# A change to a kernel

A Trainium2 kernel in raw Bass. Each change is traced through the code before it is run; then its result is given, and at the end why.

## The inputs

From the reference program:

~~~python
D_MODEL = 1024
BATCH = 1
SEQ = 512
DEPTH = 2
DEC_BATCH = 8
DEC_SEQ = 4
PAST_LEN = 4096
PAGE_SIZE = 128
MIX_WIDTH = D_MODEL
H_GLA = 4
DV_GLA = (MIX_WIDTH // 2) // H_GLA
DK_GLA = DV_GLA // 2
GATE_RANK = 16
GATE_TEMP = 16.0
H_RET = 4
DK_RET = (MIX_WIDTH // 2) // H_RET
DV_RET = DK_RET
D_FF = ((8 * D_MODEL // 3 + 127) // 128) * 128
CHUNK = 64
ROPE_BASE = 10000.0
EPS = 1e-6
PROJ_SIZES = (H_GLA * DK_GLA, H_GLA * DK_GLA, H_GLA * DV_GLA, H_GLA * DV_GLA, GATE_RANK,
              H_RET * DK_RET, H_RET * DK_RET, H_RET * DV_RET, H_RET * DV_RET)
PROJ_COLS = sum(PROJ_SIZES)
kernel_name = "hymba_gla_retnet_macaron_step"
_drawn_inputs = setup_inputs
def setup_inputs(seed: int = 0) -> dict:
    key = jax.random.key(seed)
    ks = jax.random.split(key, 16)
    f = jnp.float32
    nrm = lambda k, shape, s: jax.random.normal(k, shape, f) * s
    return {
        "x_prompt": nrm(ks[0], (BATCH, SEQ, D_MODEL), 1.0),
        "x_sample": nrm(ks[1], (DEC_BATCH, DEC_SEQ, D_MODEL), 1.0),
        "state_gla": nrm(ks[2], (DEPTH, DEC_BATCH, H_GLA, DK_GLA, DV_GLA), 2.0),
        "state_ret": nrm(ks[3], (DEPTH, DEC_BATCH, H_RET, DK_RET, DV_RET), 2.0),
        "norm_g": 1.0 + nrm(ks[4], (DEPTH, 6, D_MODEL), 0.05),
        "w1_gu": nrm(ks[5], (DEPTH, D_MODEL, 2 * D_FF), D_MODEL ** -0.5),
        "w1_down": nrm(ks[6], (DEPTH, D_FF, D_MODEL), D_FF ** -0.5),
        "w2_gu": nrm(ks[7], (DEPTH, D_MODEL, 2 * D_FF), D_MODEL ** -0.5),
        "w2_down": nrm(ks[8], (DEPTH, D_FF, D_MODEL), D_FF ** -0.5),
        "w_in": nrm(ks[9], (DEPTH, D_MODEL, PROJ_COLS), D_MODEL ** -0.5),
        "w_a2": nrm(ks[10], (DEPTH, GATE_RANK, H_GLA * DK_GLA), GATE_RANK ** -0.5),
        "b_a": nrm(ks[11], (DEPTH, H_GLA * DK_GLA), 0.1),
        "gn_gla": 1.0 + nrm(ks[12], (DEPTH, H_GLA * DV_GLA), 0.05),
        "gn_ret": 1.0 + nrm(ks[13], (DEPTH, H_RET * DV_RET), 0.05),
        "w_out": nrm(ks[14], (DEPTH, MIX_WIDTH, D_MODEL), MIX_WIDTH ** -0.5),
    }
def setup_inputs(seed=0):
    import zlib
    import numpy as np
    out = dict(_drawn_inputs(seed))
    spreads = {}
    factors = {}
    for name, (base, spread) in spreads.items():
        noise = np.random.default_rng([zlib.crc32(name.encode()), seed]).standard_normal(out[name].shape)
        drawn = base * np.exp(spread * noise) if base else spread * noise
        out[name] = __import__('jax').numpy.asarray(drawn.astype(out[name].dtype))
    for name, factor in factors.items():
        out[name] = (out[name] * factor).astype(out[name].dtype)
    return out
~~~

## The kernel

This version passes the check below. Parts that the changes do not touch are left out, as marked.

~~~python
from contextlib import ExitStack
import concourse.bass as bass
from concourse import mybir
F32 = mybir.dt.float32
F32R = mybir.dt.float32r
U8 = mybir.dt.uint8
ALU = mybir.AluOpType
ACT = mybir.ActivationFunctionType
AX = mybir.AxisListType
P = 128
EPS = 1e-6
LN_EXP = "natural_log_exp_and_others"
GATE_TEMP = 16.0
SPLIT_SLOTS = 4
UNITS = 4
UNIT_KT = 8
CH = 128
LEVELS = (64, 32, 16, 8, 4, 2, 1)
X_PARTS = 4
class Signal:
    def __init__(self, sem, per_layer):
        self.sem, self.per = sem, per_layer
    def at(self, l, i):
        return l * self.per + (i + 1)
def const_layout(HR, T, TS, NS):
    cols, at = {}, 0
# ... lines 27 to 32 left out
def trunk_kernel(nc, x_prompt, x_sample, state_gla, state_ret, norm_g, w1_gu, w1_down, w2_gu, w2_down,
                 w_in, w_a2, b_a, gn_gla, gn_ret, w_out, consts, masks,
                 y_prompt, y_sample, gla_p, ret_p, gla_s, ret_s, gammas):
    DEPTH, NS, HG, DKG, DV = state_gla.shape
    HR, DKR = state_ret.shape[2:4]
    TP, D = x_prompt.shape[1:]
    DS = x_sample.shape[1]
    TS = NS * DS
    T = TP + TS
    HALF = T // 2
    TA = 2 * CH
    TOK = (slice(0, TA), slice(TA, T))
    KD = D // P
    KP = KD // 2
    FF = w1_down.shape[1]
    KF = FF // P
    GR = w_a2.shape[1]
    NCH = TP // CH
    HA = HG + HR
    QT = HG * DKG // P
    NN = norm_g.shape[1]
    DOWN_KT = [(KF + UNITS - 1 - u) // UNITS for u in range(UNITS)]
    FULL_KT = [KD] * UNITS
    HELD_UNITS = (0, 1, 2)
    HELD = sum(DOWN_KT[u] for u in HELD_UNITS)
    cc, _ = const_layout(HR, T, TS, NS)
# ... lines 59 to 69 left out
    IN_GROUPS = (("qk_a", 0), ("q_r", RET_Q), ("k_r", RET_K), ("v_a", GLA_V), ("v_r", RET_V),
                 ("g_a", GLA_G), ("g_r", RET_G))
    NIN = 1 + UNITS * len(IN_GROUPS)
    UP_GROUPS, DOWN_GROUPS, OUT_GROUPS = KF // 2, KD, KD // UNITS
    UP = (0, UP_GROUPS + DOWN_GROUPS + len(IN_GROUPS) + OUT_GROUPS)
    DOWN = (UP[0] + UP_GROUPS, UP[1] + UP_GROUPS)
    WIN = DOWN[0] + DOWN_GROUPS
    WOUT = WIN + len(IN_GROUPS)
    GROUPS = DOWN[1] + DOWN_GROUPS
    NL = len(LEVELS)
# ... lines 80 to 88 left out
    ROT0 = 1 + UNITS
    V_LAST = 5 * UNITS
    G0 = V_LAST + 1
    S = NCH
    QUADS = P // TS
    KR, KG = HR * P, QT * P
    IN_ORDER = (1, 2, 3, 0) + tuple(range(4, NIN))
    IN_BANK = [6, 0, 2, 4] + [2 * (t % 2) for t in range(4, NIN)]
# ... lines 97 to 107 stand in the diff
            return ctx.enter_context(nc.sbuf_tensor(name, shape, dt))
        def sem(name):
            return ctx.enter_context(nc.semaphore(name))
        def sig(name, per_layer):
            return Signal(sem(name), per_layer)
        def overlay(*tensors):
            out = []
            with ExitStack() as place:
                for name, shape, dt in tensors:
                    out.append(place.enter_context(nc.sbuf_tensor(name, shape, dt)))
            return out
        x = sb("x", [P, KD, T])
        raw = sb("raw", [P, UNITS, UNIT_KT, P])
        w_hi = sb("w_hi", [P, SPLIT_SLOTS, UNIT_KT // 2, P], F32R)
        w_lo = sb("w_lo", [P, SPLIT_SLOTS, UNIT_KT // 2, P], F32R)
        cst = sb("cst", [P, consts.shape[1]])
# ... lines 124 to 135 left out
        _, held = overlay(("ahead_of_held", [P, KD * T], F32), ("held", [P, HELD, 2, P], F32R))
# ... lines 137 to 140 left out
        _, v_spread, k_spread = overlay(
# ... lines 142 to 160 left out
        v_tok, k_tok, a_ret, s_ret, o_tok, rms, v_ret_s = overlay(
            ("v_tok", [P, 2, HA, P], F32),
            ("k_tok", [P, HR * P + QT * P], F32),
            ("a_ret", [P, HR, CH], F32),
            ("s_ret", [P, 2, HR, DV], F32),
            ("o_tok", [P, HA, P], F32), ("rms", [P, 2, HA], F32), ("v_ret_s", [TS, HR, P], F32))
        v_rows, = overlay(("v_rows", [P, 2, HA, P], F32R))
        _, y_out, o_lo, o_hi = overlay(("ahead_of_v_t", [P, 7 * QT * T + QT * HALF], F32), ("y_out", [P, KD, T], F32),
# ... lines 169 to 175 stand in the diff
        QW = NS * TS
        q_gla_s = acc[:, 0:QT * QW].rearrange("p (q t) -> p q t", t=QW)
        q_ret_s = v_tok[:, 0].rearrange("p h v -> p (h v)")[:, 0:HR * QW].rearrange("p (h t) -> p h t", t=QW)
        def v_by_batch(i):
            return v_rows[:, (i + 1) % 2].rearrange("p h v -> p (h v)")[:, 0:NS * DV].rearrange("p (b v) -> p b v", b=NS)
        ps = ctx.enter_context(nc.psum_tensor("ps", [P, 8, 512], F32))
        ps_row = ps.rearrange("p b c -> p (b c)")
        def pair(i):
            at = 2 * i * 512 + 512 - TA
            return ps_row[:, at:at + T]
        def bank_part(bank, a):
            return ps[:, bank, 512 - TA:512] if a == 0 else ps[:, bank + 1, 0:T - TA]
        def c(name, parts=P):
            a, b = cc[name]
            return cst[0:parts, a:b]
        ident, ones, eps = c("ident"), c("ones"), c("eps")
# ... lines 192 to 199 left out
        raw_ready = [sem(f"raw_ready{i}") for i in range(UNITS)]
# ... lines 201 to 203 left out
        split_used = [sem(f"split_used{i}") for i in range(SPLIT_SLOTS)]
        x_turned = sem("x_turned")
        s_zeroed = sem("s_zeroed")
        w_a2_loaded, a_loaded = sem("w_a2_loaded"), sem("a_loaded")
# ... lines 208 to 213 stand in the diff
        acc_step = sig("acc_step", 3 * (KD - 2))
        post_sum, post_log, post_ready = sig("post_sum", 3 * 2), sig("post_log", 3 * 2), sig("post_ready", 3 * 2)
        x_ready = sig("x_ready", 3 * 2 * KP)
        y_scaled = sig("y_scaled", 3 * 2 * KP)
        gate_scaled, up_scaled = sig("gate_scaled", 2 * KF), sig("up_scaled", 2 * KF)
        gate_silu, h_prod = sig("gate_silu", 2 * KF), sig("h_prod", 2 * KF)
        hh_ready, h_ready = sig("hh_ready", 2 * KF), sig("h_ready", 2 * KF)
        in_read = sig("in_read", NIN)
        z_ready, z_abs, z_min = sig("z_ready", 1), sig("z_abs", 1), sig("z_min", 1)
        z_exp, z_ln, log_gate, b_ready = sig("z_exp", 1), sig("z_ln", 1), sig("log_gate", 1), sig("b_ready", 1)
        swapped, rot_parts, rotated = sig("swapped", 2 * HR), sig("rot_parts", 2 * HR), sig("rotated", 2 * HR)
        silu_done = sig("silu_done", HA)
        diff_ready, exp_ready, prod_ready = sig("diff_ready", NL + 1), sig("exp_ready", NL + 2), sig("prod_ready", NL + 2)
# ... lines 227 to 240 left out
        v_masked, s_delta, s_updated = sig("v_masked", HA), sig("s_delta", HA), sig("s_updated", HA)
# ... lines 242 to 251 left out
        def wait(eng, signal, l, i):
            eng.wait_ge(signal.sem, signal.at(l, i))
        def split_slot(u, half):
            return 2 * (u % 2) + half
        def half_units(kt):
            return (0, 0, (kt + 1) // 2), (1, (kt + 1) // 2, kt // 2)
        UNIT_ORDER = tuple((u, half) for u in range(UNITS) for half in range(2))
        PAIR_ORDER = ((0, 0), (1, 0), (0, 1), (1, 1)) + UNIT_ORDER[4:]
        def wait_unit(eng, g, u):
            eng.wait_ge(split_used[split_slot(u, 1)], 2 * g + (u // 2 + 2))
        def wait_in_tile(eng, l, t):
            wait_unit(eng, l * GROUPS + (WIN + (t - 1) // UNITS), (t - 1) % UNITS)
        def y_buf(q):
            return y_out if q == 1 else y
# ... lines 266 to 272 stand in the diff
            else:
                eng.wait_ge(x_ready.sem, X0 + (l * 3 + q - 1) * 2 * KP + a * KP + k // 2 + 1)
        def weight_place(u, half, k0, n, keep, third=False):
            if third:
                return w_third[:, k0:k0 + n, 0, :], w_third[:, k0:k0 + n, 1, :]
            if keep:
                at = sum(DOWN_KT[:u]) + k0
                return held[:, at:at + n, 0, :], held[:, at:at + n, 1, :]
            s = split_slot(u, half)
            return w_hi[:, s, 0:n, :], w_lo[:, s, 0:n, :]
# ... lines 283 to 291 left out
        def _(sp):
            sp.dma_start(cst[:, 0:cc["cos"][0]], consts[:, 0:cc["cos"][0]]).then_inc(loaded, 16)
# ... lines 294 to 297 left out
            def unit(g, u, rows, kt):
                sp.wait_ge(split_ready[split_slot(u, 1)], 2 * g + (u // 2 + 1))
                sp.sem_inc(units_issued, 1)
                sp.dma_start(raw[:, u, 0:kt, :], rows.rearrange("(k p) m -> p k m", p=P)).then_inc(raw_ready[u], 16)
            def k_parts(g, w, l, cols, kts):
                k0 = 0
# ... lines 304 to 338 left out
            sp.dma_start(y_sample.rearrange("b t d -> (b t) d"), y_tok[0:TS, NCH, :]).then_inc(stored, 16)
            sp.wait_ge(stored, 4 * 16)
        @block.gpsimd
        def _(pool):
# ... lines 343 to 345 left out
            def group(g, kts, order=UNIT_ORDER, keep=(), first=False):
                for i, (u, half) in enumerate(order):
                    _, k0, n = half_units(kts[u])[half]
                    hi, lo = weight_place(u, half, k0, n, u in keep, first and u == 2)
                    pool.wait_ge(hi_split, g * (2 * UNITS) + (i + 1))
                    pool.tensor_tensor(lo, raw[:, u, k0:k0 + n, :], hi.bitcast(F32), ALU.subtract)\
                        .then_inc(split_ready[split_slot(u, half)], 1)
# ... lines 353 to 358 left out
            def mask_queries(l):
                pool.wait_ge(tables_loaded, 16)
                wait(pool, o_ready, l, NCH - 2)
# ... lines 362 to 366 left out
                for n, src, dst in ((QT, q_dec, q_gla_s), (HR, q_r, q_ret_s)):
                    for b0, nb in ((0, NS - 1), (NS - 1, 1)):
                        t0, at, step_ = TP + b0 * DS, b0 * (TS + DS), (TS + DS if nb > 1 else DS)
# ... lines 370 to 395 left out
        def _(pe):
            for s in range(SPLIT_SLOTS):
                pe.sem_inc(split_used[s], 1)
            def wait_split(g, u, half):
                pe.wait_ge(split_ready[split_slot(u, half)], 2 * g + (u // 2 + 3))
            def products(wh, wl, hi, lo, kx, bank, start, stop, parts=(0, 1)):
                for n, (w, v) in enumerate(((wh, hi), (wh, lo), (wl, hi))):
                    for a in parts:
                        mm = pe.matmul(bank_part(bank, a), w, v[:, kx, TOK[a]], start=(start and n == 0),
                                       stop=(stop and n == 2))
                return mm
            def unit(g, u, kt, hi, lo, k0, bank, first, last, before_k=None, halves=(0, 1)):
                for half, h0, n in half_units(kt):
                    if half not in halves:
                        continue
                    s = split_slot(u, half)
                    wait_split(g, u, half)
                    for k in range(n):
                        if before_k:
                            before_k(k0 + h0 + k)
                        mm = products(w_hi[:, s, k, :], w_lo[:, s, k, :], hi, lo, k0 + h0 + k, bank, first and h0 + k == 0, last and h0 + k == kt - 1)
                    mm.then_inc(split_used[s], 1)
            def keep_clock_up(n):
                for _ in range(n):
                    pe.matmul(ps[:, 6, 0:2 * P], ones, cst[:, 0:2 * P], start=True, stop=True)
            def pre_stats(l, q):
                wait(pe, xsq_step, l, q * KP + KP - 1)
                for a in range(2):
                    mm = pe.matmul(bank_part(6, a), ones, x_sq[:, 0, TOK[a]], start=True, stop=True)
                mm.then_inc(pre_sum.sem, 1)
            def up_chunk(g, par):
                for j in range(2):
                    unit(g, 2 * par + j, KD, xs_hi, xs_lo, 0, 4 * par + 2 * j, True, True)
            def first_three(l, q, g0):
                for a in range(2):
                    for half, k0, n in half_units(KD):
# ... lines 432 to 434 left out
                        for k in range(n):
                            wait(pe, xs_ready, l, (q * 2 + a) * KD + k0 + k)
                            for j in range(2):
# ... lines 438 to 440 left out
                                if a == 1 and k == n - 1:
                                    mm.then_inc(split_used[s], 1)
                            if a == 0 and k0 + k == 1 and (l, q) in STATS_BEHIND:
                                post_stats(*STATS_BEHIND[l, q], 1)
                    for half, k0, n in half_units(KD):
                        if a == 0:
                            wait_split(g0, 2, half)
                        for k in range(n):
                            mm = products(w_third[:, k0 + k, 0, :], w_third[:, k0 + k, 1, :], xs_hi, xs_lo, k0 + k, 4,
                                          k0 + k == 0, k0 + k == KD - 1, parts=(a,))
                        if a == 1:
                            mm.then_inc(split_used[split_slot(2, half)], 1)
# ... lines 453 to 459 stand in the diff
                unit(g0, 3, KD, xs_hi, xs_lo, 0, 6, True, True)
                with pe.Fori(1, UP_GROUPS) as i:
                    for par in range(2):
# ... lines 463 to 465 left out
                def down_tile(m, par, before_k=None):
                    k0 = 0
                    for u in range(UNITS):
                        unit(l * GROUPS + DOWN[f] + m, u, DOWN_KT[u], h_hi, h_lo, k0, 2 * par, u == 0, u == UNITS - 1,
# ... lines 470 to 473 left out
                with pe.Fori(1, DOWN_GROUPS // 2 - 1) as i:
                    for par in range(2):
                        pe.wait_ge(y_read.sem, l * y_read.per + i * 2 + (2 * f * (KD + 1) + par - 1))
                        down_tile(i * 2 + par, par)
                wait(pe, y_read, l, 2 * f * (KD + 1) + KD - 4)
                down_tile(KD - 2, 0)
                wait(pe, y_read, l, 2 * f * (KD + 1) + KD - 3)
                last_down_tile(l, f)
            def last_down_tile(l, f):
                g = l * GROUPS + DOWN[f] + KD - 1
                starts = [sum(DOWN_KT[:u]) for u in range(UNITS)]
                for a, order in ((0, (0, 1, 2, 3)), (1, (3, 0, 1, 2))):
                    for u in order:
                        for half, h0, n in half_units(DOWN_KT[u]):
# ... lines 488 to 491 left out
                            for k in range(n):
# ... lines 493 to 495 left out
                                if k == n - 1 and a == (0 if u in HELD_UNITS else 1):
                                    mm.then_inc(split_used[s], 1)
# ... lines 498 to 503 left out
            def post_stats(l, q, a):
                wait(pe, acc_step, l, q * (KD - 2) + KD - 3)
                pe.matmul(bank_part(4, a), ones, acc[:, TOK[a]], start=True, stop=False)
                wait(pe, y_sq, l, q * (KD + 1) + KD - 1 + a)
                pe.matmul(bank_part(4, a), ones, sq[:, (KD - 1) % 2, TOK[a]], start=False, stop=True)\
                    .then_inc(post_sum.sem, 1)
# ... lines 510 to 523 left out
            def gate_logits(l):
                wait(pe, in_read, l, 3)
                pe.wait_ge(w_a2_loaded, l * 32 + 32)
                for q in range(QT):
                    for a in range(2):
                        mm = pe.matmul(bank_part(4 + 2 * q, a), w_a2_sb[:, q * P:(q + 1) * P],
                                       tmp[0:2 * GR, 0, TOK[a]], start=True, stop=True)
                mm.then_inc(z_ready.sem, 1)
            def level_scores(l, n):
                m = LEVELS[n]
                wait(pe, prod_ready, l, 2 + n)
                if n == 0:
                    wait(pe, z_min, l, 0)
                if n >= 2:
# ... lines 538 to 561 stand in the diff
            def turn(l, c_):
                t0, b0 = c_ * CH, BANK0[c_]
                if c_ == 0:
                    wait(pe, in_read, l, V_LAST)
                    wait(pe, rotated, l, 2 * HR - 1)
                    wait(pe, scores_taken, l, NL + 1)
                elif c_ == 1:
                    wait(pe, o_normed, l, 0)
                elif c_ == 2:
# ... lines 571 to 582 left out
            def turn_sample(l, part):
                b0 = BANK0[S]
                if part == 0:
                    wait(pe, rows_spread, l, 0)
                    wait(pe, o_normed, l, NCH - 2)
                else:
                    wait(pe, o_gated, l, NCH - 3)
# ... lines 590 to 594 left out
            def scores(l, c_):
                t0, n, b0 = c_ * CH, (TS if c_ == S else CH), BANK0[c_]
                if c_ == S:
                    b0 = BANK0[NCH - 1] + 1
                    wait(pe, state_ready, l, NCH - 1)
# ... lines 600 to 611 left out
                for h in range(HG):
                    q, p = h // 2, h % 2
                    at = (HR + q) * P + p * DKG
# ... lines 615 to 656 left out
            def out_sample(l, heads):
# ... lines 658 to 672 left out
                for b in range(NS):
                    for h in heads:
                        if h < HG:
                            rows = slice(h % 2 * DKG, (h % 2 + 1) * DKG)
                            queries, state = q_gla_s[rows, h // 2, b * TS:(b + 1) * TS], gla_state[rows, h // 2, b, :]
                        else:
                            queries, state = q_ret_s[:, h - HG, b * TS:(b + 1) * TS], ret_state[:, h - HG, b, :]
# ... lines 680 to 682 left out
            def sample_delta(l, i):
                h = UPDATE_ORDER[i]
                wait(pe, v_masked, l, i)
                if i == 0:
                    wait(pe, k_low, l, 0)
                if i >= 2:
                    wait(pe, s_updated, l, i - 2)
                else:
                    wait(pe, o_gated, l, S - 1)
                tile = HR + h // 2 if h < HG else h - HG
                keys = k_split[:, tile * P:(tile + 1) * P]
                for a in range(2):
                    mm = pe.matmul(ps[:, 2 * (i % 2) + a, :], keys,
                                   v_by_batch(i)[:, a * NS // 2:(a + 1) * NS // 2, :], start=True, stop=True)
                mm.then_inc(s_delta.sem, 1)
# ... lines 698 to 722 left out
            def first_out_pair(l):
                g = l * GROUPS + WOUT
                for half, k0, n in half_units(KD):
                    for j in range(2):
                        wait_split(g, j, half)
                    for k in range(n):
                        if k0 + k == BACK_S_AT:
                            back(l, S)
                        wait(pe, ol_ready, l, k0 + k)
                        for j in range(2):
                            s = split_slot(j, half)
                            products(w_hi[:, s, k, :], w_lo[:, s, k, :], o_hi, o_lo, k0 + k, 4 + 2 * j, k0 + k == 0,
                                     k0 + k == KD - 1, parts=(0,))
                for j in range(2):
                    for half, k0, n in half_units(KD):
                        s = split_slot(j, half)
                        for k in range(n):
                            wait(pe, ol_ready, l, 2 * HA + k0 + k)
                            mm = products(w_hi[:, s, k, :], w_lo[:, s, k, :], o_hi, o_lo, k0 + k, 4 + 2 * j, k0 + k == 0,
                                          k0 + k == KD - 1, parts=(1,))
# ... lines 743 to 759 stand in the diff
                mm = pe.transpose(ps[:, 4, d * TS:(d + 1) * TS], x_tok[0:TS, NCH, d * P:(d + 1) * P], ident[0:TS, 0:TS])
            mm.then_inc(x_turned, 1)
            for d in range(KD):
                if d % (KD // X_PARTS) == 0:
# ... lines 764 to 768 left out
                for c_ in range(NCH):
# ... lines 770 to 799 left out
            for a in range(2):
                if a:
                    wait(pe, post_log, DEPTH - 1, 5)
                else:
                    wait(pe, y_read, DEPTH - 1, 3 * (KD + 1) - 1)
                for d in range(KD):
                    wait_x(pe, DEPTH, 0, a, d)
# ... lines 807 to 816 left out
        def _(act):
# ... lines 818 to 827 left out
            def post_root(l, q, a):
                wait(act, post_sum, l, 2 * q + a)
                root(acc[:, TOK[a]], bank_part(4, a), 2 * q + a, post_log, post_ready, l)
            def split_high(g, u, kts, halves_of=(0, 1), keep=False, third=False):
                for half in halves_of:
                    if half == 0:
                        act.wait_ge(raw_ready[u], g * 16 + 16)
                    _, k0, n = half_units(kts[u])[half]
                    if not keep and not third:
                        act.wait_ge(split_used[split_slot(u, half)], 2 * g + (u // 2 + 1))
                    hi, _ = weight_place(u, half, k0, n, keep, third)
                    act.activation(hi, raw[:, u, k0:k0 + n, :], ACT.Copy).then_inc(hi_split, 1)
# ... lines 840 to 846 left out
            def pre_norm(l, q, first=0):
# ... lines 848 to 852 left out
                if l == 0 and q == 0:
                    act.dma_start(cst[:, cc["cos"][0]:], consts[:, cc["cos"][0]:]).then_inc(tables_loaded, 16)
# ... lines 855 to 871 left out
            def up_pair(l, f, i, next_kts):
                for par in range(2):
                    at = l * gate_scaled.per + i * 2 + (f * KF + par + 1)
                    act.wait_ge(gate_scaled.sem, at)
                    act.activation(tmp[:, 0, :], tmp[:, 0, :], ACT.Silu).then_inc(gate_silu.sem, 1)
                    act.wait_ge(h_prod.sem, at)
# ... lines 878 to 885 left out
            def first_units(l, q, units):
                if q == 2 and l == DEPTH - 1:
                    return
                g = first_group(l + q // 2, (q + 1) % 3)
                for u, half in units:
                    split_high(g, u, FULL_KT, (half,))
# ... lines 892 to 902 left out
            def evict(l, q, m, cols=slice(0, T)):
                tile = pair((2 if q == 1 else 0) + m % 2)[:, cols]
                if m >= 2:
                    wait(act, acc_step, l, q * (KD - 2) + max(m - 2, 1) - 1)
                act.activation(sq[:, m % 2, cols], tile, ACT.Square).then_inc(y_sq.sem, 1)
                act.activation(y_buf(q)[:, m, cols], tile, ACT.Copy, scale=post_gain(l, q, m))\
                    .then_inc(y_read.sem, 1)
            def post_norm(l, q, g0, last_unit, after_tile=None):
# ... lines 911 to 915 left out
                for m in range(KD - 1):
                    split_before(l, q, g0, m)
                    wait_unit(act, *last_unit(g0, m))
                    evict(l, q, m)
                    split_behind(l, q, g0, m)
# ... lines 921 to 934 stand in the diff
                evict(l, q, KD - 1, TOK[0])
                first_units(l, q, UNIT_ORDER[2:4])
                post_root(l, q, 0)
                last = q == 2 and l == DEPTH - 1
# ... lines 939 to 942 left out
                evict(l, q, KD - 1, TOK[1])
# ... lines 944 to 988 left out
            def take_sample(l, part):
                wait(act, turned, l, S + part)
                bank = ps[:, BANK0[S] + part, :].rearrange("p (h v) -> p h v", v=DV)
                act.activation((v_gla_s, v_ret_s)[part][:, :, :], bank[0:TS], ACT.Copy)
                act.activation(v_split[:, HG * part:HG * part + HG, :], bank, ACT.Copy).then_inc(v_high.sem, 1)
# ... lines 994 to 997 left out
            def store_prompt_states(l):
                last = NCH - 1
                wait(act, state_ready, l, last)
                for p in range(2):
                    act.dma_start(gla_p[l, 0].rearrange("(q p) k v -> p k q v", p=2)[p],
                                  s_gla[p * DKG:(p + 1) * DKG, last % 2, p, :, :]).then_inc(states_stored, 16)
                act.dma_start(ret_p[l, 0].rearrange("h k v -> k h v"), s_ret[:, last % 2, :, :])\
                    .then_inc(states_stored, 16)
            def high_outputs(l, part):
                if part == 0:
                    wait(act, first_gated, l, 0)
                wait(act, o_gated, l, (0, NCH - 2, S - 1)[part])
                for h in range(HA):
# ... lines 1011 to 1019 stand in the diff
                    wait(act, s_updated, l, i)
                    act.dma_start(ret_s[l, :, h - HG].rearrange("b k v -> k b v"), ret_state[:, h - HG, :, :])\
                        .then_inc(states_stored, 16)
                elif h % 2:
                    wait(act, s_updated, l, i)
                    act.dma_start(gla_s[l, :, h - 1:h + 1].rearrange("b p k v -> (p k) b v"),
                                  gla_state[:, h // 2, :, :]).then_inc(states_stored, 16)
            act.preload_act_table_set(LN_EXP)
            act.dma_start(x_tok[0:TS, NCH, :], x_sample.rearrange("b t d -> (b t) d")).then_inc(loaded, 16)
# ... lines 1029 to 1040 left out
            for l in range(DEPTH):
# ... lines 1042 to 1053 left out
                act.activation(e_buf[:, :, :], e_buf[:, :, :], ACT.Exp, scale=-1.0).then_inc(z_exp.sem, 1)
                wait(act, z_exp, l, 0)
                act.activation(e_buf[:, :, :], e_buf[:, :, :], ACT.Ln, bias=ones[:, 0:1]).then_inc(z_ln.sem, 1)
# ... lines 1057 to 1111 left out
            act.activation(y_tok[0:TS, NCH, 0:W], ps[0:TS, 0, :], ACT.Copy).then_inc(y_copied, 1)
            act.wait_ge(states_stored, DEPTH * STATE_DMAS)
        @block.vector
        def _(dve):
# ... lines 1116 to 1129 left out
            def up(l, f):
                with dve.Fori(0, UP_GROUPS) as i:
                    for par in range(2):
                        at = l * gate_scaled.per + i * 2 + (f * KF + par + 1)
                        wait(dve, pre_ready, l, 2 * f)
                        wait_unit(dve, l * GROUPS + UP[f] + i, 2 * par + 1)
# ... lines 1136 to 1139 left out
                        dve.wait_ge(gate_silu.sem, at)
                        dve.wait_ge(up_scaled.sem, at)
                        dve.tensor_tensor(tmp[:, 0, :], tmp[:, 0, :], tmp[:, 1, :], ALU.mult).then_inc(h_prod.sem, 1)
                        dve.wait_ge(hh_ready.sem, at)
# ... lines 1144 to 1146 left out
                        dve.wait_ge(h_ready.sem, at)
# ... lines 1148 to 1155 left out
            def residual(l, q, pre=None):
# ... lines 1157 to 1159 left out
                for a in range(2):
                    n = TOK[a].stop - TOK[a].start
                    wait(dve, post_ready, l, 2 * q + a)
                    def scale_y(j):
                        yj = y_buf(q)[:, 2 * j:2 * j + 2, TOK[a]]
                        dve.tensor_tensor(yj, yj, acc[:, TOK[a]].rearrange("p (k t) -> p k t", k=1).broadcast_to([P, 2, n]),
                                          ALU.mult).then_inc(y_scaled.sem, 1)
                    def add_y(j):
                        wait(dve, y_scaled, l, (2 * q + a) * KP + j)
                        xj = x[:, 2 * j:2 * j + 2, TOK[a]]
                        dve.tensor_tensor(xj, xj, y_buf(q)[:, 2 * j:2 * j + 2, TOK[a]], ALU.add).then_inc(x_ready.sem, 1)
# ... lines 1171 to 1182 left out
            def take_tile(l, t):
# ... lines 1184 to 1188 left out
                if t == 0:
                    dve.tensor_tensor(tmp[0:2 * GR, 0, :], src[0:2 * GR], r[0:2 * GR], ALU.mult).then_inc(in_read.sem, 1)
# ... lines 1191 to 1195 left out
                dve.scalar_tensor_tensor(out=out[:, i, :], in0=src, scalar=scale, in1=r, op0=ALU.mult,
                                         op1=ALU.mult).then_inc(in_read.sem, 1)
            def rotate(l, n):
# ... lines 1199 to 1202 left out
                dve.scalar_tensor_tensor(out=buf[:, n % HR, :], in0=buf[:, n % HR, :], scalar=scale, in1=cos,
                                         op0=ALU.mult, op1=ALU.mult).then_inc(rot_parts.sem, 1)
                wait(dve, rot_parts, l, n)
                dve.tensor_tensor(buf[:, n % HR, :], buf[:, n % HR, :], tmp[:, 1, :], ALU.add).then_inc(rotated.sem, 1)
            def by_block(buf, w, m):
                return buf[:, :, 0:w].rearrange("p q (n h m) -> p q n h m", h=2, m=m)
            def exponents(l, s):
                if s == "q":
                    return
                wait(dve, prod_ready, l, STEPS.index(s) - 1)
# ... lines 1213 to 1225 left out
            def products(l, s):
                queries, keys = qk_a[:, 0:QT, :], qk_a[:, QT:2 * QT, :]
                j = STEPS.index(s)
                wait(dve, exp_ready, l, j)
                if s == "q":
                    dve.tensor_copy(chunk_decay[:, :, 0:NCH], e_buf[:, :, CH - 1:TP:CH])
                    dve.tensor_copy(chunk_decay[:, :, NCH:NCH + NS], e_buf[:, :, TP + DS - 1:T:DS])
                    dve.tensor_tensor(q_dec[:, :, :], queries, e_buf[:, :, :], ALU.mult).then_inc(prod_ready.sem, 1)
                elif s == "k":
                    dve.tensor_tensor(k_dec[:, :, :], keys, e_buf[:, :, :], ALU.mult).then_inc(prod_ready.sem, 1)
                else:
                    m = LEVELS[s]
                    w = T if m < DS else TP
                    if s:
                        wait(dve, scores_ready, l, s - 1)
# ... lines 1241 to 1252 stand in the diff
                if n == 0:
                    wait(dve, a_zeroed, l, 0)
                for p in range(2):
                    if n < NL:
                        m = LEVELS[n]
                        mask = msk[:, n * (CH // 2):(n + 1) * (CH // 2)]
                        nb = CH // (2 * m)
# ... lines 1260 to 1277 stand in the diff
                            o = dve.copy_predicated(a_gla[:, p, :, hh, :], mask.broadcast_to([P, NCH, CH]),
                                                    ps[:, 4 + 2 * p + hh, :].rearrange("p (c t) -> p c t", t=CH))
                    else:
                        mask = msk[0:TS, NL * (CH // 2):NL * (CH // 2) + TS].rearrange("p (x t) -> p x t", x=1)
# ... lines 1282 to 1306 left out
            def decay_scores(l, c_):
                t0 = c_ * CH
                wait(dve, ret_scores, l, c_)
                if c_ == S:
                    dve.tensor_tensor(a_ret_s.rearrange("p h t -> p (h t)"), ps[0:TS, BANK0[NCH - 1] + 1, 0:HR * TS],
                                      c("decay_mask_s", TS), ALU.mult).then_inc(a_ret_ready.sem, 1)
                else:
                    if c_:
                        wait(dve, o_ready, l, c_ - 1)
                    dve.tensor_tensor(a_ret.rearrange("p h t -> p (h t)"), ps[:, BANK0[c_], :], c("decay_mask"),
                                      ALU.mult).then_inc(a_ret_ready.sem, 1)
# ... lines 1318 to 1321 left out
            def update_states(l, c_):
# ... lines 1323 to 1328 left out
                for q in range(QT):
                    delta = ps[:, b0 + 3, (QT + q) * DV:(QT + q + 1) * DV]
                    for p in range(2):
                        rows = slice(p * DKG, (p + 1) * DKG)
# ... lines 1333 to 1364 left out
            def gate_outputs(l, c_):
                t0, n = c_ * CH, TS if c_ == S else CH
                wait(dve, silu_done, l, HA - 1)
# ... lines 1368 to 1380 left out
            def low_outputs(l, part):
                for h in range(HA):
                    wait(dve, oh_ready, l, part * HA + h)
# ... lines 1384 to 1386 left out
            def mask_values(l, i):
# ... lines 1388 to 1390 left out
                dve.tensor_tensor(v_by_batch(i), v_split[:, h:h + 1, :].bitcast(F32).broadcast_to([P, NS, DV]),
                                  c("batch_mask").rearrange("p (b x) -> p b x", x=1).broadcast_to([P, NS, DV]),
                                  ALU.mult).then_inc(v_masked.sem, 1)
            def update_sample_state(l, i):
# ... lines 1395 to 1397 left out
                if h < HG:
                    rows, q = slice(h % 2 * DKG, (h % 2 + 1) * DKG), h // 2
# ... lines 1400 to 1408 left out
                o.then_inc(s_updated.sem, 1)
# ... lines 1410 to 1424 left out
            dve.tensor_copy(x[:, :, TP:T], ps[:, 4, 0:KD * TS].rearrange("p (d t) -> p d t", t=TS)).then_inc(x_ready.sem, 1)
            for d in range(KD):
                dve.wait_ge(x_turned, d + 2)
                dve.tensor_copy(x[:, d, 0:TP], ps[:, TURN_BANKS[d % 3], :]).then_inc(x_ready.sem, 1)
# ... lines 1429 to 1445 left out
            for l in range(DEPTH):
# ... lines 1447 to 1450 left out
                for t in IN_ORDER:
# ... lines 1452 to 1463 left out
                    if t == UNITS:
                        wait(dve, z_abs, l, 0)
                        for q in range(QT):
                            o = dve.tensor_scalar(k_lvl[:, q, :], pair(2 + q), vecs[:, bass.ds(l * QT + (V_BA + q), 1)], 0.0,
# ... lines 1468 to 1474 stand in the diff
                        wait(dve, z_min, l, 0)
                        dve.tensor_tensor(k_lvl[:, :, :], k_lvl[:, :, :], e_buf[:, :, :], ALU.subtract)\
                           .then_inc(log_gate.sem, 1)
                        wait(dve, log_gate, l, 0)
                        for q in range(QT):
                            o = dve.tensor_tensor_scan(b_cum[:, q, :], c("scan_keep"), k_lvl[:, q, :], 0.0, ALU.mult, ALU.add)
# ... lines 1481 to 1487 left out
                    if t == DIAG_SLOT:
                        wait(dve, prod_ready, l, NL + 1)
# ... lines 1490 to 1521 left out
                mask_values(l, 1)
                for i in range(2):
                    update_sample_state(l, i)
# ... lines 1525 to 1531 stand in the diff
                residual(l, 1, pre=(l, 2))
                up(l, 1)
                for m in range(KD):
                    add_squares(l, 2, m)
                residual(l, 2, pre=(l + 1, 0) if l + 1 < DEPTH else None)
            dve.wait_ge(y_turned, 4)
            for c_ in range(NCH // 2, NCH):
                dve.tensor_copy(y_tok[:, c_, W:2 * W], ps[:, 2 * c_ + 1, :]).then_inc(y_copied_dve, 1)
            dve.wait_ge(y_turned, 5)
            dve.tensor_copy(y_tok[0:TS, NCH, W:2 * W], ps[0:TS, 2, :]).then_inc(y_copied_dve, 1)
# ... lines 1542 to 1545 left out
def _tables(np, HR, DKR, TP, NS, DS):
    TS = NS * DS
    T = TP + TS
# ... lines 1549 to 1555 left out
    half = DKR // 2
# ... lines 1557 to 1578 left out
    parts = []
# ... lines 1580 to 1582 left out
    parts.append(np.eye(CH, dtype=bool))
    return tab, np.concatenate(parts, 1).astype(np.float32), [float(g) for g in gam]
def kernel(**inputs):
# ... lines 1586 to 1592 left out
    DEPTH, NS, HG, DKG, DV = given["state_gla"].shape
    HR, DKR = given["state_ret"].shape[2:4]
    B, TP, D = given["x_prompt"].shape
    DS = given["x_sample"].shape[1]
# ... lines 1597 to 1607 left out
~~~

## The check

Each version is built for the chip and then run in the instruction-level simulator with its race detector on. The run must end, and the outputs must be finite and agree with the reference within bounds. A version can fail by a data race, a semaphore race, a deadlock, NaN or inf, wrong values, a read of memory that it has not written, or a refusal by the build. The simulator fills memory that was never written with NaN and refuses most reads of bytes that still belong to an earlier tile.

## Change 1, to the kernel above

~~~diff
--- before.py
+++ after.py
@@ -97,11 +97,12 @@
     IN_SLOT_STEPS = {23: ("turn", 0), 24: ("scores", 0), 25: ("out", 0), 26: ("turn", 1)}
     HALF_STEPS = {"out": ("squares", "root"), "scores": ("scores", "state")}
     TURN_BANKS = (7, 4, 5)
-    WARM_UP, WARM_NORM = 7, 2
+    WARM_UP, WARM_OUT = 7, 5
     assert NCH == 4
     BANK0 = (4, 4, 0, 4, 0)
     BACK_BANKS = ((2, 3), (5, 7), (1, 3), (5, 7), (1, 3))
     BACK_S_AT = 6
+    DELTAS_BEHIND = {1: (0, 1), 2: (2, 3), 3: (4,), 4: (5,), 5: (6,), 6: (7,)}
     UPDATE_ORDER = tuple(range(HG, HA)) + tuple(range(HG))
     with ExitStack() as ctx:
         def sb(name, shape, dt=F32):
@@ -169,7 +170,7 @@
                                        ("o_lo", [P, HA, T], F32R), ("o_hi", [P, HA, T], F32R))
         assert KD == HA == 2 * HR
         _, x_sq = overlay(("ahead_of_g_t", [P, (7 * QT + HA) * T + QT * HALF], F32), ("x_sq", [P, KD, T], F32))
-        _, q_lvl = overlay(("ahead_of_g_t2", [P, (7 * QT + HA) * T + QT * HALF], F32), ("q_lvl", [P, QT, 2, HALF], F32))
+        _, q_lvl = overlay(("ahead_of_g_t2", [P, (7 * QT + HA) * T + QT * HALF], F32), ("q_lvl", [P, QT, HALF], F32))
         _, w_third = overlay(("ahead_of_a_gla", [P, (7 * QT + 2 * HA + 2 * HR) * T + QT * HALF], F32),
                              ("w_third", [P, UNIT_KT, 2, P], F32R))
         sb("h_place", [P, 2 * KF * T])
@@ -208,6 +209,7 @@
         a_high, a_split, a_done = sig("a_high", 1), sig("a_split", 1), sig("a_done", 1)
         xh_ready, xs_ready = sig("xh_ready", 3 * 2 * KD), sig("xs_ready", 3 * 2 * KD)
         xsq_ready, xsq_step, pre_sum = sig("xsq_ready", 3 * KP), sig("xsq_step", 3 * KP), sig("pre_sum", 3)
+        out_part_done = sig("out_part_done", 1)
         part_done, held_used = sig("part_done", 2), sig("held_used", 2 * len(HELD_UNITS))
         pre_log, pre_ready = sig("pre_log", 3), sig("pre_ready", 3)
         y_sq, y_read = sig("y_sq", 3 * (KD + 1)), sig("y_read", 3 * (KD + 1))
@@ -266,7 +268,7 @@
         held_ends = [sum(DOWN_KT[:u + 1]) * 2 * P for u in HELD_UNITS]
         needs = [min(n for n, end in enumerate(held_ends) if end >= min((k + 1) * T, held_ends[-1])) for k in range(KD)]
         HELD_PLACE = {k: n for k, n in enumerate(needs) if k == 0 or n != needs[k - 1]}
-        STATS_BEHIND = {(l, q): (l, 0) if q else (l - 1, 2) for l in range(DEPTH) for q in range(2) if l or q}
+        STATS_BEHIND = {(l, q): (l, q - 1) if q else (l - 1, 2) for l in range(DEPTH) for q in range(3) if l or q}
         def wait_x(eng, l, q, a, k):
             if l == 0 and q == 0:
                 eng.wait_ge(x_ready.sem, k + 2)
@@ -453,7 +455,7 @@
             def ffn(l, f):
                 g0 = l * GROUPS + UP[f]
                 if l == 0 or f == 1:
-                    keep_clock_up(WARM_UP)
+                    keep_clock_up(WARM_OUT if f else WARM_UP)
                 first_three(l, 2 * f, g0)
                 pre_stats(l, 2 * f)
                 wait(pe, pre_log, l, 2 * f)
@@ -538,24 +540,28 @@
                     wait(pe, scores_taken, l, n - 1 if LEVELS[n - 1] < DS else n - 2)
                 for c_ in range(NCH):
                     for hh in range(QT):
-                        at = (c_ % 2 * QT + hh) * CH
-                        mm = pe.matmul(ps[:, 4 + 2 * (n % 2) + c_ // 2, at:at + CH].rearrange("p (a t) -> p a t", a=2),
-                                       k_lvl[:, hh, c_ * CH:(c_ + 1) * CH],
-                                       q_lvl[:, hh, :, c_ * CH // 2:(c_ + 1) * CH // 2], start=True, stop=True)
+                        at = (c_ * QT + hh) * (CH // 2)
+                        for p in range(2):
+                            rows = slice(p * DKG, (p + 1) * DKG)
+                            mm = pe.matmul(ps[:, 4 + 2 * (n % 2) + p, at:at + CH // 2],
+                                           k_lvl[rows, hh, c_ * CH:(c_ + 1) * CH],
+                                           q_lvl[rows, hh, c_ * CH // 2:(c_ + 1) * CH // 2], start=True, stop=True)
                 if m < DS:
                     wait(pe, scores_taken, l, n - 1)
                     pe.sem_inc(sample_begun, 1)
                     for hh in range(QT):
-                        mm = pe.matmul(ps[0:TS, 4 + 2 * ((n + 1) % 2), hh * TS:(hh + 1) * TS].rearrange("p (a t) -> p a t", a=2),
-                                       k_lvl[:, hh, TP:T], q_lvl[:, hh, :, TP // 2:HALF], start=True, stop=True)
+                        for p in range(2):
+                            rows = slice(p * DKG, (p + 1) * DKG)
+                            mm = pe.matmul(ps[0:TS, 4 + 2 * ((n + 1) % 2) + p, hh * TS // 2:(hh + 1) * TS // 2],
+                                           k_lvl[rows, hh, TP:T], q_lvl[rows, hh, TP // 2:HALF], start=True, stop=True)
                 mm.then_inc(scores_ready.sem, 1)
             def diagonal_scores(l, sample):
                 wait(pe, diag_prod, l, 0)
                 wait(pe, scores_taken, l, NL if sample else NL - 1)
                 pe.sem_inc(sample_begun, 1)
                 t0, t1, n = (TP, T, TS) if sample else (0, TP, P)
-                for p in range(2):
-                    for hh in range(QT):
+                for hh in range(QT):
+                    for p in range(2):
                         mm = pe.matmul(ps[0:n, 4 + 2 * p + hh, 0:t1 - t0], ones[p * DKG:(p + 1) * DKG, 0:n],
                                        e_buf[p * DKG:(p + 1) * DKG, hh, t0:t1], start=True, stop=True)
                 mm.then_inc(scores_ready.sem, 1)
@@ -743,17 +749,31 @@
                         mm.then_inc(split_used[s], 1)
             def out_projection(l):
                 first_out_pair(l)
-                sample_delta(l, 0)
-                sample_delta(l, 1)
-                for m in range(2, KD):
-                    wait(pe, y_read, l, (KD + 1) + m - 2)
-                    unit(l * GROUPS + (WOUT + m // UNITS), m % UNITS, KD, o_hi, o_lo, 0, 4 + 2 * (m % 2), True, True)
-                    for i in range(m, m + 1) if m < KD - 2 else range(HA - 2, HA) if m == KD - 2 else ():
+                for m in range(1, KD - 1):
+                    if m > 1:
+                        wait(pe, y_read, l, (KD + 1) + m - 2)
+                        unit(l * GROUPS + (WOUT + m // UNITS), m % UNITS, KD, o_hi, o_lo, 0, 4 + 2 * (m % 2), True, True)
+                    for i in DELTAS_BEHIND[m]:
                         sample_delta(l, i)
-                wait(pe, y_read, l, (KD + 1) + KD - 2)
+                wait(pe, y_read, l, (KD + 1) + KD - 3)
+                last_out_tile(l)
+            def last_out_tile(l):
+                g, u = l * GROUPS + (WOUT + (KD - 1) // UNITS), (KD - 1) % UNITS
                 for a in range(2):
-                    post_stats(l, 1, a)
-                keep_clock_up(WARM_NORM)
+                    for half, k0, n in half_units(KD):
+                        s = split_slot(u, half)
+                        if a == 0:
+                            wait_split(g, u, half)
+                        for k in range(n):
+                            mm = products(w_hi[:, s, k, :], w_lo[:, s, k, :], o_hi, o_lo, k0 + k, 6, k0 + k == 0,
+                                          k0 + k == KD - 1, parts=(a,))
+                        if a == 1:
+                            mm.then_inc(split_used[s], 1)
+                            if half == 0:
+                                wait(pe, y_read, l, (KD + 1) + KD - 2)
+                                post_stats(l, 1, 0)
+                    if a == 0:
+                        mm.then_inc(out_part_done.sem, 1)
             pe.wait_ge(loaded, LOADS)
             pe.transpose(ps[:, 5, 0:NV], vec_rows[0:NV, :], ident[0:NV, 0:NV]).then_inc(vec_turned, 1)
             for d in range(KD):
@@ -921,14 +941,15 @@
                     if after_tile:
                         after_tile(l, m)
                 if q == 1:
-                    first_units(l, q, UNIT_ORDER[0:3])
+                    first_units(l, q, UNIT_ORDER[0:2])
+                    after_tile(l, KD - 1)
+                    wait(act, out_part_done, l, 0)
+                    evict(l, q, KD - 1, TOK[0])
+                    post_root(l, q, 0)
+                    first_units(l, q, UNIT_ORDER[2:3])
                     wait_unit(act, *last_unit(g0, KD - 1))
-                    for a in range(2):
-                        evict(l, q, KD - 1, TOK[a])
+                    evict(l, q, KD - 1, TOK[1])
                     first_units(l, q, UNIT_ORDER[3:4])
-                    after_tile(l, KD - 1)
-                    for a in range(2):
-                        post_root(l, q, a)
                     return
                 first_units(l, q, UNIT_ORDER[0:2])
                 wait(act, part_done, l, q // 2)
@@ -1011,9 +1032,8 @@
                     act.activation(o_hi[:, h, CONV[part]], v_t[:, h, CONV[part]], ACT.Copy, scale=head_gain(l, h))\
                         .then_inc(oh_ready.sem, 1)
             def store_behind(l, m):
-                for i in range(m - 1, m if m < KD - 1 else HA):
-                    if i >= 0:
-                        store_sample_state(l, i)
+                for i in DELTAS_BEHIND.get(m - 1, ()):
+                    store_sample_state(l, i)
             def store_sample_state(l, i):
                 h = UPDATE_ORDER[i]
                 if h >= HG:
@@ -1241,12 +1261,9 @@
                     else:
                         wait(dve, a_zeroed, l, 0)
                     dve.tensor_tensor(k_lvl[:, :, 0:w], keys[:, :, 0:w], e_buf[:, :, 0:w], ALU.mult)
-                    for p in range(2):
-                        rows = slice(p * DKG, (p + 1) * DKG)
-                        o = dve.tensor_tensor(q_lvl[rows, :, p, 0:w // 2].rearrange("p q (n m) -> p q n m", m=m),
-                                              by_block(queries, w, m)[rows, :, :, 1, :],
-                                              by_block(e_buf, w, m)[rows, :, :, 1, :], ALU.mult)
-                    o.then_inc(prod_ready.sem, 1)
+                    dve.tensor_tensor(q_lvl[:, :, 0:w // 2].rearrange("p q (n m) -> p q n m", m=m),
+                                      by_block(queries, w, m)[:, :, :, 1, :],
+                                      by_block(e_buf, w, m)[:, :, :, 1, :], ALU.mult).then_inc(prod_ready.sem, 1)
             def take_scores(l, n):
                 ahead_of_wait(dve)
                 wait(dve, scores_ready, l, n)
@@ -1260,18 +1277,15 @@
                         o = dve.copy_predicated(
                             a_gla[:, p].rearrange("p c x (n h m) -> p (c x) n h m", h=2, m=m)[:, :, :, 1, :],
                             mask.rearrange("p (x n m) -> p x n m", x=1, m=m).broadcast_to([P, 2 * NCH, nb, m]),
-                            ps[:, 4 + 2 * (n % 2):6 + 2 * (n % 2), :]
-                            .rearrange("p a (x h t) -> p (a x) h t", h=2, t=CH // 2)[:, :, p, :]
-                            .rearrange("p x (n m) -> p x n m", m=m))
+                            ps[:, 4 + 2 * (n % 2) + p, :].rearrange("p (x n m) -> p x n m", x=2 * NCH, m=m))
                         if m < DS:
                             nb = TS // (2 * m)
                             o = dve.copy_predicated(
                                 a_gla_s[:, p].rearrange("p x (n h m) -> p x n h m", h=2, m=m)[:, :, :, 1, :],
                                 mask[0:TS, 0:TS // 2].rearrange("p (x n m) -> p x n m", x=1, m=m)
                                 .broadcast_to([TS, 2, nb, m]),
-                                ps[0:TS, 4 + 2 * ((n + 1) % 2), 0:QT * TS]
-                                .rearrange("p (x h t) -> p x h t", h=2, t=TS // 2)[:, :, p, :]
-                                .rearrange("p x (n m) -> p x n m", m=m))
+                                ps[0:TS, 4 + 2 * ((n + 1) % 2) + p, 0:QT * TS // 2]
+                                .rearrange("p (x n m) -> p x n m", x=QT, m=m))
                     elif n == NL:
                         mask = msk[:, NL * (CH // 2):NL * (CH // 2) + CH].rearrange("p (x t) -> p x t", x=1)
                         for hh in range(QT):
@@ -1468,7 +1482,6 @@
                                                   ALU.add, ALU.min)
                         o.then_inc(z_min.sem, 1)
                         dve.memset(a_gla.rearrange("p a c x t -> p (a c x t)"), 0.0)
-                        dve.memset(q_lvl.rearrange("p q a t -> p (q a t)"), 0.0)
                         dve.memset(a_gla_s.rearrange("p a x t -> p (a x t)"), 0.0).then_inc(a_zeroed.sem, 1)
                     if t == SCAN_SLOT:
                         wait(dve, z_ln, l, 0)
@@ -1525,7 +1538,7 @@
                     mask_values(l, i + 2)
                 for m in range(KD):
                     add_squares(l, 1, m)
-                    for i in range(m, m + 1) if 2 <= m < KD - 2 else range(HA - 2, HA) if m == KD - 2 else ():
+                    for i in DELTAS_BEHIND.get(m, ()) if m > 1 else ():
                         update_sample_state(l, i)
                         if i + 2 < HA:
                             mask_values(l, i + 2)
~~~

### Trace

1. Hunks in order.
   - Constants: `WARM_NORM` gives way to `WARM_OUT = 5`; `DELTAS_BEHIND` is added.
   - `q_lvl` shrinks to `[P, QT, HALF]`.
   - New signal `out_part_done`, one per layer.
   - `STATS_BEHIND` gains keys `(l, 2)`.
   - `ffn` warm-up count, bank 6.
   - `level_scores`: K=64 row tiles, banks 4 to 7; the diagonal loop order is swapped.
   - `out_projection`/`last_out_tile`: banks 4 to 7, `split_used`, `y_read`.
   - ACT `post_norm`, q = 1 tail.
   - `store_behind` follows the new table.
   - DVE level products, `take_scores`, the removed `q_lvl` memset, and the DVE delta loop.

2. Sizes: DKG=64, QT=2, T=544, HALF=272, TS=32, KD=HA=8, NL=7. The DVE product writes `q_lvl[:, :, 0:w // 2]` on all 128 partitions: 256 columns for m≥4, 272 for m=2 and 1. PE reads `c_ * CH // 2` up to 256, and `TP // 2:HALF` only when m<DS, where w=T. Does anything still need the zeros? Each matmul now contracts one head's 64 rows on both operands, so no masked half is read. All bytes read are written by the product before `prod_ready`. The memset closes as unneeded; `a_zeroed` still increments on the `a_gla_s` memset.

3. Output layout. PE writes `at = (c_ * QT + hh) * 64`, eight blocks filling 512 columns of bank `4+2*(n%2)+p`. DVE reads that bank as `x=2 * NCH`, with nb·m=64. `a_gla[:, p]` is flattened `(c x)`, the same order c_·2+hh. Sample: columns 0:16 and 16:32, read as x=2, nb·m=16. Values agree.

4. Row tiles. The Trainium skill (PSUM page) says writes from different row tiles into one bank × quadrant collide. Here p=0 always writes the even bank of the pair and p=1 the odd. Sample writes for n=5 use banks 4 and 5 after `scores_taken` 4. For n=6 the prompt takes 4 and 5 after `scores_taken` 5, the sample 6 and 7 after the same. Diagonal: p=0 has 4 and 5, p=1 has 6 and 7, in either loop order. Operands start at partition 0 or 64, legal tile rows. The last matmul carries the increment; the TensorE page says matmuls complete in program order. No fault.

5. Reuse of `q_lvl`: level s waits `scores_ready` s-1 before rewriting it, so PE has finished. For s=0 the `a_zeroed` wait is kept. The buffer only shrinks inside its overlay.

6. Delta schedule, as a possible cycle. PE: deltas 0,1 after the first pair; 2,3 after tile 2; 4 after 3; 5 after 4; 6 after 5; 7 after 6. DVE before its loop does updates 0 and 1 and masks 2 and 3, so deltas 2 and 3 can run. At m=2 it does update 2, mask 4, update 3, mask 5; that needs tile 2 evicted, and ACT does so. Delta 4 needs `s_updated` 2 and `v_masked` 4, both from m=2. Delta 7 needs update 5 from m=4 and mask 7, also m=4. No cycle.

7. Stores: m=2 stores 0,1; m=3 stores 2,3; m=4 to 7 store 4 to 7. Store 3 at m=3 waits update 3, which DVE performs at m=2. Store 7 comes from `after_tile(l, KD - 1)`, before the last eviction; update 7 follows `add_squares` 6 and delta 7, which PE issues before `last_out_tile`. All eight are stored once, so the DMA total stays.

8. Last tile. PE waits `y_read` (9)+5, tile 5 out of banks 6 and 7. Part 0 fills bank 6 and raises `out_part_done`. Part 1, half 0 fills bank 7, then `split_used[2]`, then `y_read` 9+6, freeing banks 4 and 5, then `post_stats(l, 1, 0)`. That waits `acc_step` 6+5 (DVE m=6) and `y_sq` 9+7, from ACT's `evict` of TOK[0]. ACT has passed `out_part_done`, then waits `post_sum`. No circle. Unit (1,0) of the next group needs slot 2 free, incremented before PE's stats. Unit (1,1) needs slot 3 and follows `wait_unit`. Order of `hi_split` stays (0,0),(0,1),(1,0),(1,1).

9. Part 1 statistics: PE now issues them in `first_three(l, 2, ..)` through `STATS_BEHIND[l, 2] = (l, 1)`, into bank 5, after tile 6 was read. ACT no longer calls `post_root(l, 1, 1)` here. Its call must come from `pre_norm`, whose lines are left out; the table is common to the (1, 0) case, which has the same PE form. `sq[1]` and `acc` part 1 are not rewritten by any printed line before then. The third tile's write of bank 4 waits `xs_ready` of part 0, behind `post_ready` of part 0, so the root has read it.

10. Are `o_hi`/`o_lo` overwritten early? Part 0 of x is now updated while PE may still read o part 1. `x_sq` starts where `o_lo` starts. `xsq_ready` counts KP per norm, not 2·KP, which fits full-width squares after part 1 of x. Part 1 needs `post_sum` of part 1, which PE issues after the whole last tile. The squaring lines are left out; the count supports order. The placement of `xs_hi`/`xs_lo` is also left out.

11. Warm-up in `ffn` f=1 writes `ps[:, 6, 0:2 * P]`. ACT's Copy of TOK[0] reads bank 6, columns 256:512. PE's last wait before it is `y_sq` 9+7, raised by the Square, not the Copy. Formerly the wait on the second Square implied the first Copy was done. Now no printed wait orders them. Bytes are disjoint (0:256 against 256:512), so only a bank conflict in time remains. Between them PE has two F32 statistics matmuls of 256 columns and twelve products of 288. At the TensorE page's N/2.4 per matmul, the twelve alone take about 1.4 µs. The ScalarE page gives the Copy about 0.4 to 0.5 µs, starting right behind the Square. An overlap is not reached in that timing.

12. Weighing. The score rewrite is consistent in layout, banks and written bytes; the delta and store chains advance. The riskiest new access is the bank 6 warm-up, held apart by `post_stats(l, 1, 0)` and the half 1 products rather than by a semaphore; next is the unseen root for part 1. No certain failure follows, so the forecast is that the version passes, with a bank conflict as the main alternative.

Verdict before the run: it passes the check (chance of passing: 70 in 100).

### Result

The version failed with a data race.

~~~text
PsumBankConflict: PSUM bank conflict (core 0): PE WRITE(ps) and the earlier Activation READ(ps) both use PSUM bank 6, partitions 0-31, and nothing orders them: the earlier instruction is Activation instruction #478 and engine PE is only synchronized with Activation instructions through #477.
Prior Instruction I-12567 : ACT Activation out=[dt.float32@y_out_set+3808:[[4352, 128], [1, 256]]] in=[dt.float32@ps_set+3328:[[4096, 128], [1, 256]], 0, dt.float32@vecs_set+31:[[116, 128], [1, 1]], 0] func=ActivationFunctionType.Copy  update:S[y_read]++1
Current Instruction I-5210 :  PE Matmult out=[dt.float32@ps_set+3072:[[4096, 128], [1, 256]]] in=[dt.float32@cst_set:[[3057, 128], [1, 256]], dt.float32@cst_set+128:[[3057, 128], [1, 128]]] start_tensor_calc=True stop_tensor_calc=True tile_size=(128, 128) tile_position=(0, 0) 
~~~

## Trying a fix

Step 11 found this pair: ACT #478 is the Copy of `evict(l, q, KD - 1, TOK[0])`, and PE I-5210 the `WARM_OUT` matmul on bank 6. PE's `y_sq` wait reaches only #477, the Square; estimated durations order nothing. The warm-up needs that Copy's `y_read`.

~~~diff
--- before.py
+++ after.py
@@ -456,4 +456,6 @@
                 g0 = l * GROUPS + UP[f]
                 if l == 0 or f == 1:
+                    if f:
+                        wait(pe, y_read, l, (KD + 1) + KD - 1)
                     keep_clock_up(WARM_OUT if f else WARM_UP)
                 first_three(l, 2 * f, g0)
~~~

The new wait counts the Copy of part 0, index 9+7, so PE is ordered behind #478 before it touches bank 6. That Copy needs only `out_part_done`, already raised, so no circle forms; the part 1 Copy's increment follows it on ACT. No space or total changes. The left-out `pre_norm`, which likely takes the part 1 root, and the placement of `xs_hi` are the remaining risks, along with later faults that the first stop hid. Chance of passing: 80 in 100.

The patched version passed the check.

The run bears out that waiting for the part 0 Copy's `y_read` removes the conflict; the patched version was not run on a chip. The patch cures the fault and keeps the whole change; it gives up only starting the warm-up before that Copy ends. One correction to the forecast: "needs only `out_part_done`" leaves out the `acc_step` wait in `evict` and the waits ahead of it on ACT; all of them are met once PE has passed its `y_sq` wait. What the forecast says of `pre_norm` is a guess at left-out lines, and the placement of `xs_hi` is not printed either.

## Why change 1 failed

The rule comes from the message: PE and ACT accesses to one PSUM bank and the same partitions need an order, even on disjoint columns. Before the change, `out_projection` called `post_stats` for both parts ahead of any bank 6 warm-up, and the second call's `y_sq` wait lay behind the first Copy in ACT's order.

The Trainium skill's PSUM page says such accesses at the same time raise `PSUM_COLLISION` and spoil reads. Whether these two overlap on a chip is unclear.

The trace in hindsight. Step 11 found the exact pair and wrote "no printed wait orders them", then closed it with "An overlap is not reached in that timing". It assumed that a duration estimate can replace an order. The check has a race detector, and step 4 had already cited the bank × quadrant rule in its form for writes from different row tiles. Step 12 then said "No certain failure follows", although the wait is missing on every schedule.

The printed code decided it: `evict` raises `y_sq` before the Copy, and the new `last_out_tile` calls `post_stats` only for part 0 before the warm-up.

Step 11 also miscounts. Only the second statistics matmul follows the `y_sq` wait; the first is issued before it. Step 12 calls the warm-up "held apart by `post_stats(l, 1, 0)` and the half 1 products", but neither waits for the Copy, and it ranks the conflict as a mere alternative.

To carry over. When a change moves or removes a wait ahead of a PSUM access, even a throwaway matmul such as a clock warm-up, find what orders it behind each other engine's last access to the same bank and partition quadrant. A wait on that access or on a later compute instruction of its engine's queue does; a wait on an earlier one does not. Neither disjoint columns nor a time estimate stands in for that order.
